# A change to a kernel

A Trainium2 kernel in raw Bass. Each change is traced through the code before it is run; then its result is given, and at the end why.

## The inputs

From the reference program:

~~~python
D_MODEL = 1024
BATCH = 1
SEQ = 1024
DEPTH = 1
HEAD_DIM_A = 128
KV_HEADS_A = 4
DILATED_GROUPS = ((128, 1), (512, 4), (2048, 16))
N_GROUPS_A = len(DILATED_GROUPS)
Q_HEADS_A = KV_HEADS_A * N_GROUPS_A
ROPE_THETA = 10000.0
GLA_HEADS = 4
GLA_DK = D_MODEL // 2 // GLA_HEADS
GLA_DV = D_MODEL // GLA_HEADS
GLA_LOWRANK = 16
GLA_GATE_TEMP = 16.0
GLA_CHUNK = 64
D_FF = -(-8 * D_MODEL // (3 * 256)) * 256
EPS = 1e-6
W_QA = Q_HEADS_A * HEAD_DIM_A
W_KA = KV_HEADS_A * HEAD_DIM_A
W_VA = KV_HEADS_A * HEAD_DIM_A
W_QB = GLA_HEADS * GLA_DK
W_KB = GLA_HEADS * GLA_DK
W_VB = GLA_HEADS * GLA_DV
W_RB = GLA_HEADS * GLA_DV
IN_SPLITS = (W_QA, W_KA, W_VA, W_QB, W_KB, W_VB, W_RB, GLA_LOWRANK, D_MODEL, D_MODEL)
D_IN = sum(IN_SPLITS)
D_OUT_A = W_VA
D_OUT_B = W_VB
kernel_name = "hybrid_dilated_attn_gla_swiglu"
_drawn_inputs = setup_inputs
def setup_inputs(seed: int = 0) -> dict:
    key = jax.random.key(seed)
    ks = jax.random.split(key, 20)
    f32 = jnp.float32
    def nrm(k, shape, scale):
        return jax.random.normal(k, shape, f32) * scale
    L = DEPTH
    return {
        "x": jax.random.normal(ks[0], (BATCH, SEQ, D_MODEL), f32),
        "positions": jax.random.randint(ks[1], (BATCH, 1), 0, 4096, dtype=jnp.int32)
                     + jnp.arange(SEQ, dtype=jnp.int32)[None, :],
        "norm1": 1.0 + nrm(ks[2], (L, D_MODEL), 0.05),
        "w_in": nrm(ks[3], (L, D_MODEL, D_IN), D_MODEL ** -0.5),
        "qn_a": 1.0 + nrm(ks[4], (L, HEAD_DIM_A), 0.05),
        "kn_a": 1.0 + nrm(ks[5], (L, HEAD_DIM_A), 0.05),
        "w_a_up": nrm(ks[6], (L, GLA_LOWRANK, W_KB), GLA_LOWRANK ** -0.5),
        "b_a": nrm(ks[7], (L, W_KB), 0.1),
        "gn_b": 1.0 + nrm(ks[8], (L, GLA_DV), 0.05),
        "w_proj_a": nrm(ks[9], (L, D_OUT_A, D_MODEL), D_OUT_A ** -0.5),
        "w_proj_b": nrm(ks[10], (L, D_OUT_B, D_MODEL), D_OUT_B ** -0.5),
        "w_out": nrm(ks[11], (L, D_MODEL, D_MODEL), 0.5 * D_MODEL ** -0.5),
        "norm2": 1.0 + nrm(ks[12], (L, D_MODEL), 0.05),
        "w_ffn_gate": nrm(ks[13], (L, D_MODEL, D_FF), D_MODEL ** -0.5),
        "w_ffn_up": nrm(ks[14], (L, D_MODEL, D_FF), D_MODEL ** -0.5),
        "w_ffn_down": nrm(ks[15], (L, D_FF, D_MODEL), 0.5 * D_FF ** -0.5),
    }
def setup_inputs(seed=0):
    import zlib
    import numpy as np
    out = dict(_drawn_inputs(seed))
    spreads = {}
    factors = {'norm1': 3.051,
     'qn_a': 8.0,
     'kn_a': 8.0,
     'w_a_up': 3.306,
     'b_a': 7.563,
     'gn_b': 7.083,
     'norm2': 2.828}
    for name, (base, spread) in spreads.items():
        noise = np.random.default_rng([zlib.crc32(name.encode()), seed]).standard_normal(out[name].shape)
        drawn = base * np.exp(spread * noise) if base else spread * noise
        out[name] = __import__('jax').numpy.asarray(drawn.astype(out[name].dtype))
    for name, factor in factors.items():
        out[name] = (out[name] * factor).astype(out[name].dtype)
    return out
~~~

## The kernel

This version passes the check below. Parts that the changes do not touch are left out, as marked.

~~~python
from contextlib import ExitStack
import concourse.bass as bass
from concourse import mybir
F32 = mybir.dt.float32
F32R = mybir.dt.float32r
I32 = mybir.dt.int32
ALU = mybir.AluOpType
ACT = mybir.ActivationFunctionType
AX = mybir.AxisListType
P = 128
HALF = 512
NEG = -1.0e30
# ... lines 13 to 18 left out
def decoder_layer(nc, x_d, pos_d, norm1_d, w_in_d, qn_d, kn_d, w_up_d, b_a_d, gn_d, w_pa_d, w_pb_d,
                  w_out_d, norm2_d, w_fg_d, w_fu_d, w_fd_d, inv_freq_d, out_d):
    S, D = x_d.shape[1], x_d.shape[2]
    NT = S // P
    NK = D // P
    FF = w_fg_d.shape[2]
    LR = w_up_d.shape[1]
    H = 4
    NG = 3
    DV = gn_d.shape[1]
    W_Q, W_KV, W_B = NG * H * P, H * P, H * P
    C_K = W_Q
    C_V = C_K + W_KV
    C_QB = C_V + W_KV
    C_KB = C_QB + W_B
    C_VB = C_KB + W_B
# ... lines 35 to 38 left out
    EPS = 1e-6
    TEMP = 16.0
    assert S == 1024 and D == 1024 and DV == 256 and C_G + 2 * D == w_in_d.shape[2]
    TA, TB, TC = 9, 6, 6
    A0, B0, C0 = 0, H * TA, H * (TA + TB)
    NC_IT = D // (2 * P)
# ... lines 45 to 56 left out
    x_t = x_d[0].rearrange("(tt p) d -> p tt d", p=P)
# ... lines 58 to 64 left out
    def sem(name):
        return ctx.enter_context(nc.semaphore(name))
    def on(stack):
        def sb(name, shape, dt=F32):
            return stack.enter_context(nc.sbuf_tensor(name, shape, dt))
        return sb
    sb = on(ctx)
    act_hi = sb("act_hi", [P, NK, S], F32R)
    act_lo = sb("act_lo", [P, NK, S], F32R)
# ... lines 74 to 76 left out
    ident = sb("ident", [P, P])
    small = sb("small", [P, 128])
    gain1, gain2 = small[:, 0:8], small[:, 8:16]
    ssq, var, rstd = small[:, 16:24], small[:, 24:32], small[:, 32:40]
# ... lines 81 to 88 stand in the diff
        sin_t = sb("sin_t", [P, NT, 64])
        q_gain = sb("q_gain", [P, P])
        k_gain = sb("k_gain", [P, P])
        near = sb("near", [P, 2 * P])
        wide = sb("wide", [P, P])
        v_raw = sb("v_raw", [P, S])
        qk_raw = sb("qk_raw", [P, 2, HALF])
# ... lines 96 to 116 left out
    with ExitStack() as mem:
        sb = on(mem)
        hold = sb("hold", [P, NT * 64 * 2 + 4 * P + P])
        xin = sb("xin", [P, NT, D])
        junk = sb("junk", [P, D])
        ang = sb("ang", [P, NT, 64])
        tra = sb("tra", [P, NT, 64])
        trb = sb("trb", [P, NT, 64])
        red = sb("red", [P, NT, 64])
        posi = sb("posi", [P, NT], I32)
# ... lines 127 to 141 stand in the diff
        bcum = sb("bcum", [P, S])
        za = sb("za", [P, HALF])
        zm = sb("zm", [P, HALF])
        raw2 = sb("raw2", [P, 2, HALF])
        dbuf = sb("dbuf", [P, 8, 2 * P])
        fbuf = sb("fbuf", [P, 2, 8, 2 * P])
        qh = sb("qh", [P, S])
        elast = sb("elast", [P, 8])
        vtok = sb("vtok", [P, NT, DV])
# ... lines 151 to 159 left out
    with ExitStack() as mem:
        sb = on(mem)
        xk = sb("xk", [P, NT, D])
        oa_hi = sb("oa_hi", [P, H, S], F32R)
        oa_lo = sb("oa_lo", [P, H, S], F32R)
        y_hi = sb("y_hi", [P, 2, S], F32R)
        y_lo = sb("y_lo", [P, 2, S], F32R)
        gl = sb("gl", [P, 2, 2, HALF])
        ya = sb("ya", [P, HALF])
        yb = sb("yb", [P, HALF])
        yf = sb("yf", [P, 2, HALF])
# ... lines 171 to 178 stand in the diff
    banks = [*(b[:, :] for b in bank), lvl_ps[:, 0, :], lvl_ps[:, 1, :], bank7[:, :]]
    s_ps, pt_ps, o_ps = banks[2], banks[3], banks[4]
    x_ps = [banks[5], banks[6]]
    ok_ps = banks[7]
    bank3 = banks[3]
# ... lines 184 to 191 stand in the diff
    pos_step = sem("pos_step")
    sin_done = sem("sin_done")
    ssq_done, var_done, rstd_done, xn_done = sem("ssq_done"), sem("var_done"), sem("rstd_done"), sem("xn_done")
    nt_ready, nt_hi, nt_lo = sem("nt_ready"), sem("nt_hi"), sem("nt_lo")
    ab_hi_done, ab_lo_done = sem("ab_hi_done"), sem("ab_lo_done")
    ab_ready, ab_done = sem("ab_ready"), sem("ab_done")
    ab_in = sem("ab_in")
# ... lines 199 to 222 left out
    xk_in = sem("xk_in")
    gl_in = [sem("gl_in0"), sem("gl_in1")]
    sig_done = sem("sig_done")
    mix_ready, mix_step, y_done, yhi_done, ylo_done = (sem(n) for n in
                                                       ("mix_ready", "mix_step", "y_done", "yhi_done", "ylo_done"))
    down_ready, acc_done = sem("down_ready"), sem("acc_done")
    out_done = sem("out_done")
    block = ctx.enter_context(nc.Block())
    def enter_phase(eng, k):
        eng.wait_ge(phase_end, 4 * k)
    def alone(eng):
        eng.sem_inc(passed, 1)
    def leave_phase(eng):
        eng.drain().then_inc(phase_end, 1)
# ... lines 237 to 256 left out
    def tokens(t, g, n):
        if g == 0:
            return t[:, P * n:P * n + P]
        if g == 1:
            r, b = n // 2, n % 2
            return t[:, 4 * P * b + r:4 * P * b + r + 4 * P - 3:4]
# ... lines 263 to 270 stand in the diff
            if len(src.shape) == 3:
                dst = dst.rearrange("p (kt n) -> p kt n", n=P)
            sp.dma_start(dst, src).then_inc(raw_in[slot_of(k)], 16)
        def free(n):
            sp.wait_ge(lo_done, n - 2)
            alone(sp)
        def load_a(h, k):
            cols = [C_V + P * h, C_K + P * h, P * h, W_KV + P * h, 2 * W_KV + P * h,
# ... lines 279 to 289 left out
        with sp.Fori(0, H) as h:
            cols = [C_KB + P * h, C_QB + P * h, C_VB + DV * h, C_VB + DV * h + P,
# ... lines 292 to 314 left out
                    load(0, k, w_fd[bass.ds(2 * P * i + P * (k - 4), P), :])
        for tt in range(NT):
            sp.wait_ge(acc_done, 16 * (NC_IT + ND_IT - 1) + 2 * tt + 2)
            sp.dma_start(out_t[:, tt, :], xk[:, tt, :]).then_inc(out_done, 16)
# ... lines 319 to 357 stand in the diff
            for j in range(8):
                n = 8 * h + j
                pool.wait_ge(t1_var, n + 1)
                pool.tensor_tensor(qk_st[:, 2, j, :], qk_st[:, 1, j, :], mhalf[:, 0:4],
                                   ALU.pow).then_inc(t1_rstd, 1)
# ... lines 363 to 365 left out
                gain = k_gain if j < 2 else q_gain
                pool.tensor_tensor(qg[:, :, :], qn[:, :, :], gain[:, None, :].broadcast_to([P, 4, P]),
                                   ALU.mult).then_inc(t1_gain, 1)
# ... lines 369 to 371 left out
                pool.tensor_tensor(rs[:, :, 0:64], qg[:, :, 64:128], sin_b, ALU.mult).then_inc(t1_sin, 1)
                pool.tensor_tensor(rs[:, :, 64:128], qg[:, :, 0:64], sin_b, ALU.mult).then_inc(t1_sin, 1)
# ... lines 374 to 400 left out
            pool.tensor_tensor(wb[:, 0, :], wb[:, 0, :], wb[:, 1, :], ALU.add).then_inc(wb_sum, 1)
            pool.wait_ge(wb_sum, 2 * h + 1)
            pool.tensor_tensor(wb[:, 0, :], wb[:, 0, :], wb[:, 2, :], ALU.add).then_inc(wb_sum, 1)
# ... lines 404 to 413 left out
        for lv in range(7):
# ... lines 415 to 418 left out
            pool.affine_select(out=v[:, :, 1, :], in_=v[:, :, 1, :], compare_op=ALU.is_ge, fill=0.0, base=0,
                               pattern=[[-2 * m, nblk], [0, m]], channel_multiplier=1).then_inc(pool_const, 1)
        pool.affine_select(out=gmask[:, 7, :], in_=gmask[:, 7, :], compare_op=ALU.not_equal, fill=1.0, base=0,
                           pattern=[[-1, P]], channel_multiplier=1).then_inc(pool_const, 1)
        pool.wait_ge(pool_const, nm0 + 17)
        for lv in range(7):
            m = 64 >> lv
            v = gmask[:, lv, :].rearrange("p (n two m) -> p n two m", two=2, m=m)
            pool.affine_select(out=v[:, :, 1, :], in_=v[:, :, 1, :], compare_op=ALU.is_ge, fill=0.0, base=m - 1,
                               pattern=[[2 * m, P // (2 * m)], [0, m]], channel_multiplier=-1
                               ).then_inc(pool_const, 1)
        def pool_head(h, tail):
            def pool_d(p):
                for lv in range(8):
# ... lines 433 to 448 left out
                    else:
# ... lines 450 to 452 left out
                        pool.tensor_tensor(dv, ref, bv, ALU.subtract).then_inc(d_done, 2)
# ... lines 454 to 465 left out
        def pool_o(h, c):
            pool.wait_ge(o_var, 8 * h + c + 1)
            pool.tensor_tensor(ost[:, 2, c:c + 1], ost[:, 1, c:c + 1], mhalf[:, 0:1],
                               ALU.pow).then_inc(o_rstd, 1)
# ... lines 470 to 480 left out
        pool.wait_ge(ob_out, 16 * H)
        leave_phase(pool)
        enter_phase(pool, 3)
        for i in range(12):
            if i >= 8:
                pool.wait_ge(stage_lo, i - 7)
            src = oa_d[i] if i < H else ob_d[i - H]
            pool.dma_start(xk[:, i % 8, :], src).then_inc(stage_in[i % 8], 16)
        pool.wait_ge(stage_lo, 12)
        pool.dma_start(xk[:, :, :], x_t).then_inc(xk_in, 16)
        gd = gate_d.rearrange("(ab f) p t -> f p ab t", ab=2)
        with pool.Fori(0, NC_IT) as i:
            for w in range(4):
                f, xh = w // 2, w % 2
                pool.wait_ge(y_done, 4 * i if w < 2 else 4 * i + w - 1)
# ... lines 496 to 541 stand in the diff
            for s in range(2 * TA):
                k, xh = s // 2, s % 2
                if xh == 0:
                    act.wait_ge(st_ready, 2 * TA * h + 2 * k)
                    hi_tile(k + 2, 3 * h + (k + 2) // 3 + 1)
                act.wait_ge(st_ready, 2 * TA * h + s + 1)
                if k == 0:
                    act.wait_ge(vtr_ready, 6 * h)
                    dst = v_raw[:, HALF * xh:HALF * xh + HALF]
# ... lines 551 to 557 left out
                act.copy(dst, banks[xh]).then_inc(st_evac, 1)
                if k > 4:
                    act.wait_ge(st_evac, 2 * TA * h + s + 1)
                    act.dma_start(gate_d[bass.ds(4 * h + k - 5, 1)].rearrange("a p t -> (a p) t")
                                  [:, HALF * xh:HALF * xh + HALF], gbuf[:, xh, :]).then_inc(gate_out[xh], 16)
                for job in JOBS_A.get(s, []):
# ... lines 564 to 570 left out
                    elif job[0] == "a":
                        act.wait_ge(t1_ready, 8 * h + j + 1)
                        act.wait_ge(t1_ss, 8 * h + j)
                        act.activation(sq[:, :, :],
                                       x_ps[X_ORDER.index(job) % 2].rearrange("p (t d) -> p t d", d=P),
                                       ACT.Square).then_inc(t1_sq, 1)
# ... lines 577 to 613 left out
        def act_head(h, tail):
            base = 2 * B0 + 2 * TB * h
# ... lines 616 to 709 left out
        for i in range(12):
            act.wait_ge(stage_in[i % 8], 16 * (i // 8 + 1))
            dst = oa_hi[:, i, :] if i < H else act_hi[:, i - H, :]
            act.copy(dst, xk[:, i % 8, :]).then_inc(stage_hi, 1)
        def pair_loop(i, it0, first, turn0, last, fn):
            for k in range(TC):
                if k == 0:
                    act.wait_ge(down_ready, 16 * (it0 + i))
                elif k < 5:
                    act.wait_ge(mix_ready, 8 * (it0 + i) + 2 * k)
# ... lines 720 to 724 left out
        def hi_y(it, w):
            f, xh = w // 2, w % 2
            act.wait_ge(y_done, 4 * it + w + 1)
            act.wait_ge(down_ready, 16 * it)
            act.copy(y_hi[:, f, HALF * xh:HALF * xh + HALF], yf[:, xh, :]).then_inc(yhi_done, 1)
        with act.Fori(0, NC_IT) as i:
            def merge(k):
                if k in (0, 2):
                    for xh in range(2):
                        act.wait_ge(gl_in[xh], 16 * (2 * i + k // 2 + 1))
                        act.activation(gl[:, xh, :, :], gl[:, xh, :, :], ACT.Sigmoid).then_inc(sig_done, 1)
                if k in (1, 3):
# ... lines 737 to 748 stand in the diff
                if k in (0, 2):
                    for xh in range(2):
                        w = k + xh
                        act.wait_ge(mix_ready, 8 * it + 4 * (k // 2) + xh + 1)
                        act.wait_ge(y_done, 4 * it + (w - 1 if w >= 2 else 0))
                        act.activation(gl[:, xh, 0, :], banks[xh], ACT.Silu).then_inc(sig_done, 1)
# ... lines 755 to 757 left out
            pair_loop(i, NC_IT, D0, D0 // 3, last, silu)
# ... lines 759 to 761 left out
    @block.vector
    def _(dve):
        def lo_tile(n, k, width=1024):
# ... lines 765 to 791 stand in the diff
            ins.then_inc(pos_step, 1)
            dve.wait_ge(pos_step, steps[0])
        step(dve.tensor_copy(posf[:, :], posi[:, :]))
        step(dve.tensor_tensor(ang[:, :, :], posf[:, :, None].broadcast_to([P, NT, 64]),
                               invf[:, None, :].broadcast_to([P, NT, 64]), ALU.mult))
        for shift, t in ((0.0, tra), (0.25, trb)):
            tt_ = t[:, :, :]
            step(dve.tensor_scalar(tt_, ang[:, :, :], 1.0 / TWO_PI, shift, ALU.mult, ALU.add))
            step(dve.tensor_scalar(tt_, tt_, ROUND, -ROUND, ALU.add, ALU.add))
            r1 = red[:, :, :]
            step(dve.scalar_tensor_tensor(out=r1, in0=tt_, scalar=-PI_C1, in1=ang[:, :, :],
                                          op0=ALU.mult, op1=ALU.add))
            step(dve.scalar_tensor_tensor(out=r1, in0=tt_, scalar=-PI_C2, in1=r1, op0=ALU.mult, op1=ALU.add))
# ... lines 805 to 820 stand in the diff
            for s in range(2 * TA):
                k, xh = s // 2, s % 2
                if xh == 0:
                    lo_tile(TA * h + k + 2, k + 2)
                for job in JOBS_A.get(s, []):
                    j = int(job[1:])
                    if job[0] == "a":
# ... lines 828 to 830 left out
                        dve.tensor_reduce(qk_st[:, 0, j, :], sq[:, :, :], AX.X, ALU.add).then_inc(t1_ss, 1)
                        dve.wait_ge(t1_ss, n + 1)
                        dve.tensor_scalar(qk_st[:, 1, j, :], qk_st[:, 0, j, :], 1.0 / P, EPS,
                                          ALU.mult, ALU.add).then_inc(t1_var, 1)
                        dve.wait_ge(t1_rstd, n + 1)
                        dve.wait_ge(t1_gain, n)
                        dve.tensor_tensor(qn[:, :, :], ps, qk_st[:, 2, j, :, None].broadcast_to([P, 4, P]),
                                          ALU.mult).then_inc(t1_norm, 1)
# ... lines 839 to 841 left out
                        dve.tensor_tensor(rc[:, :, :].rearrange("p t (a f) -> p t a f", a=2),
                                          qg[:, :, :].rearrange("p t (a f) -> p t a f", a=2), cb,
                                          ALU.mult).then_inc(t1_cos, 1)
# ... lines 845 to 847 left out
                        dve.tensor_tensor(rot[:, j % 2, :, 0:64], rc[:, :, 0:64], rs[:, :, 0:64],
                                          ALU.subtract).then_inc(rot_done, 1)
                        dve.tensor_tensor(rot[:, j % 2, :, 64:128], rc[:, :, 64:128], rs[:, :, 64:128],
                                          ALU.add).then_inc(rot_done, 1)
# ... lines 852 to 925 left out
        def dve_head(h, tail):
            def dve_z(xh):
# ... lines 928 to 937 left out
                for c in range(4):
                    cols = slice(HALF * xh + P * c, HALF * xh + P * c + P)
                    dve.tensor_tensor_scan(bcum[:, cols], zm[:, P * c:P * c + P], za[:, P * c:P * c + P], 0.0,
                                           ALU.add, ALU.subtract).then_inc(b_done, 1)
            def dve_f(p):
                cols = slice(2 * P * p, 2 * P * p + 2 * P)
# ... lines 944 to 989 left out
        def dve_m(h, c):
# ... lines 991 to 994 left out
            else:
                dve.wait_ge(state_done, n)
                dve.wait_ge(el_done, 4 * h + c // 2 + 1)
                dve.scalar_tensor_tensor(out=state[:, (c + 1) % 2, :], in0=state[:, c % 2, :],
                                         scalar=elast[:, c:c + 1], in1=ok_ps[:, DV:2 * DV],
                                         op0=ALU.mult, op1=ALU.add).then_inc(state_done, 1)
            dve.tensor_scalar(ost[:, 1, c:c + 1], ost[:, 0, c:c + 1], 1.0 / DV, EPS,
                              ALU.mult, ALU.add).then_inc(o_var, 1)
        def dve_gate(h):
            dve.wait_ge(g_done, h + 1)
            for j in range(4):
# ... lines 1006 to 1008 left out
                dve.scalar_tensor_tensor(out=t, in0=t, scalar=gn[:, e:e + 1],
                                         in1=g_t[:, e, HALF * xh:HALF * xh + HALF], op0=ALU.mult,
                                         op1=ALU.mult).then_inc(ob_gated, 1)
# ... lines 1012 to 1014 left out
        for kind, j in rest_b():
            if kind == "m":
                dve_m(H - 1, j)
        dve_gate(H - 1)
        leave_phase(dve)
        enter_phase(dve, 3)
        for i in range(12):
            dve.wait_ge(stage_hi, i + 1)
            hi, lo = (oa_hi[:, i, :], oa_lo[:, i, :]) if i < H else (act_hi[:, i - H, :], act_lo[:, i - H, :])
# ... lines 1024 to 1035 stand in the diff
                                          y_hi[:, f, HALF * xh:HALF * xh + HALF].bitcast(F32),
# ... lines 1037 to 1049 stand in the diff
                dve.wait_ge(mix_ready, 8 * i + 4 * f + xh + 3)
                dve.wait_ge(sig_done, 4 * i + w + 1)
                dve.wait_ge(y_done, 4 * i + w)
                dve.wait_ge(yhi_done, 4 * i + (w - 1 if w >= 2 else 0))
                dve.wait_ge(ylo_done, 4 * i + (w - 1 if w >= 2 else 0))
                dve.tensor_tensor(ya[:, :], banks[xh], gl[:, xh, 0, :], ALU.mult).then_inc(mix_step, 1)
                dve.tensor_tensor(yb[:, :], banks[2 + xh], gl[:, xh, 1, :], ALU.mult).then_inc(mix_step, 1)
# ... lines 1057 to 1067 stand in the diff
                f, xh = w // 2, w % 2
                dve.wait_ge(mix_ready, 8 * it + 4 * f + xh + 3)
                dve.wait_ge(sig_done, 4 * it + w + 1)
                dve.wait_ge(yhi_done, 4 * it + (w - 1 if w >= 2 else 0))
                dve.wait_ge(ylo_done, 4 * it + (w - 1 if w >= 2 else 0))
                dve.tensor_tensor(yf[:, xh, :], banks[2 + xh], gl[:, xh, 0, :], ALU.mult).then_inc(y_done, 1)
            finish_pair(it, D0 + TC * i, last, swiglu)
# ... lines 1075 to 1078 left out
    def _(pe):
        def three(ps, lhs_hi, lhs_lo, rhs_hi, rhs_lo, first, last):
            pe.matmul(ps, lhs_hi, rhs_hi, start=first, stop=False)
            pe.matmul(ps, lhs_hi, rhs_lo, start=False, stop=False)
            return pe.matmul(ps, lhs_lo, rhs_hi, start=False, stop=last)
        def stream(ps, k, hi, lo, xh, kts=NK):
            for kt in range(kts):
                cols = slice(P * kt, P * kt + P)
                t = slice(HALF * xh, HALF * xh + HALF)
                mm = three(ps, w_hi[:, slot_of(k), cols], w_lo[:, slot_of(k), cols],
                           hi[:, kt, t], lo[:, kt, t], kt == 0, kt == kts - 1)
            return mm
        def norm_turn(j, xt):
# ... lines 1092 to 1116 stand in the diff
                if at < 2:
                    pe.wait_ge(t2_evac, 8 * h)
                else:
                    kind, j = X_ORDER[at - 2][0], int(X_ORDER[at - 2][1:])
# ... lines 1121 to 1123 left out
                        pe.wait_ge(t1_norm, 8 * h + j + 1)
                    else:
                        pe.wait_ge(t2_evac, 8 * h + j + 1)
                return x_ps[at % 2]
# ... lines 1128 to 1133 stand in the diff
                if b in need:
                    pe.wait_ge(t2_evac, 8 * h + need[b])
                for i in range(2):
                    g, n, prev = unit(b, i)
# ... lines 1138 to 1146 left out
                    mm = pe.matmul(o if prev else o[:, P:], q, kk, start=True, stop=True)
                mm.then_inc(s_ready, 1)
            def pe_t(b):
# ... lines 1150 to 1153 left out
                for i in range(2):
                    _, _, prev = unit(b, i)
                    for kb in range(0 if prev else 1, 2):
                        at = P * (2 * i + kb)
                        mm = pe.transpose(pt_ps[:, at:at + P], sm[:, b % 2, i, P * kb:P * kb + P], ident[:, :])
                mm.then_inc(pt_ready, 1)
            def pe_pv(b):
# ... lines 1161 to 1164 left out
                for i in range(2):
# ... lines 1166 to 1170 left out
                    mm = pe.matmul(o, vt[:, u, :], pt[:, b % 2, i, 1, :], start=not prev, stop=True)
                mm.then_inc(pv_ready, 1)
            for s in range(2 * TA):
# ... lines 1174 to 1177 left out
                stream(banks[xh], k, act_hi, act_lo, xh).then_inc(st_ready, 1)
                for job in JOBS_A.get(s, []):
                    j = int(job[1:])
                    if job[0] == "v":
                        ps = x_bank(job)
                        pe.wait_ge(st_evac, 2 * TA * h + (1 if j == 0 else 2))
                        for i in range(4):
                            u = 4 * j + i
                            mm = pe.transpose(ps[:, P * i:P * i + P], tokens(v_raw[:, :], u // 8, u % 8), ident[:, :])
                        mm.then_inc(vtr_ready, 1)
                    elif job[0] == "a":
                        ps = x_bank(job)
                        pe.wait_ge(st_evac, 2 * TA * h + j + 3)
                        for i in range(4):
                            mm = pe.transpose(ps[:, P * i:P * i + P], qk_raw[:, j % 2, P * i:P * i + P], ident[:, :])
                        mm.then_inc(t1_ready, 1)
                    elif job[0] == "b":
                        ps = x_bank(job)
                        pe.wait_ge(rot_done, 16 * h + 2 * j + 2)
                        for i in range(4):
                            mm = pe.transpose(ps[:, P * i:P * i + P], rot[:, j % 2, i, :], ident[:, :])
# ... lines 1199 to 1212 left out
        def pe_head(h, tail):
            base = 2 * B0 + 2 * TB * h
# ... lines 1215 to 1222 left out
            def pe_v(j):
# ... lines 1224 to 1228 left out
                for i in range(4):
                    mm = pe.transpose(bank3[:, P * i:P * i + P], raw2[:, j % 2, P * i:P * i + P], ident[:, :])
                mm.then_inc(vb_ready, 1)
            def pe_l(c):
                p, cols = c // 2, slice(P * (c % 2), P * (c % 2) + P)
# ... lines 1234 to 1262 left out
        def pe_m(h, c):
            n = 8 * h + c
            p, cols = c // 2, slice(P * (c % 2), P * (c % 2) + P)
# ... lines 1266 to 1275 left out
        def pe_t(h, c):
# ... lines 1277 to 1279 left out
            for e in range(2):
                mm = pe.transpose(bank3[:, P * e:P * e + P], obn[:, c % 2, P * e:P * e + P], ident[:, :])
            mm.then_inc(obt_ready, 1)
# ... lines 1283 to 1289 left out
        def pair(it, n0, src_a, src_b, kts_a):
            for k in range(4):
                f = k // 2
                pe.wait_ge(lo_done, n0 + k + 1)
                for xh in range(2):
                    w = 2 * f + xh
                    if k % 2 == 0:
                        pe.wait_ge(y_done, 4 * it + (w - 1 if w >= 2 else 0))
                        stream(banks[xh], k, *src_a, xh, kts_a).then_inc(mix_ready, 1)
                    else:
                        stream(banks[2 + xh], k, *src_b, xh).then_inc(mix_ready, 1)
            pe.wait_ge(lo_done, n0 + TC)
            for d in range(16):
                tt, nh = d // 2, d % 2
                if d % 8 == 0:
                    pe.wait_ge(ylo_done, 4 * it + 3 + d // 8)
                pe.wait_ge(acc_done, 16 * it + (d - 3 if d >= 4 else 0))
                cols = slice(P * tt, P * tt + P)
                for kt in range(2):
                    out = slice(HALF * nh, HALF * nh + HALF)
                    mm = three(banks[4 + d % 4], y_hi[:, kt, cols], y_lo[:, kt, cols],
                               w_hi[:, slot_of(4 + kt), out], w_lo[:, slot_of(4 + kt), out], kt == 0, kt == 1)
                mm.then_inc(down_ready, 1)
# ... lines 1313 to 1323 stand in the diff
    ctx.close()
_INS = ["x", "positions", "norm1", "w_in", "qn_a", "kn_a", "w_a_up", "b_a", "gn_b", "w_proj_a", "w_proj_b",
        "w_out", "norm2", "w_ffn_gate", "w_ffn_up", "w_ffn_down"]
def kernel(**inputs):
# ... lines 1328 to 1339 left out
~~~

## The check

Each version is built for the chip and then run in the instruction-level simulator with its race detector on. The run must end, and the outputs must be finite and agree with the reference within bounds. A version can fail by a data race, a semaphore race, a deadlock, NaN or inf, wrong values, a read of memory that it has not written, or a refusal by the build. The simulator fills memory that was never written with NaN and refuses most reads of bytes that still belong to an earlier tile.

## Change 1, to the kernel above

~~~diff
--- before.py
+++ after.py
@@ -81,8 +81,8 @@
     b_a = small[:, 40:44]
     gn = small[:, 44:46]
     mhalf = small[:, 48:56]
-    w_up = sb("w_up", [LR, H * P])
-    ab_t = sb("ab_t", [LR, S])
+    w_up = sb("w_up", [2 * LR, H * P])
+    ab_t = sb("ab_t", [2 * LR, S])
     with ExitStack() as mem:
         sb = on(mem)
         cos_t = sb("cos_t", [P, NT, 64])
@@ -127,15 +127,14 @@
         posf = sb("posf", [P, NT])
         invf = sb("invf", [P, 64])
         ab_raw = sb("ab_raw", [P, NK, LR])
-        ab_hi = sb("ab_hi", [P, NK, LR], F32R)
-        ab_lo = sb("ab_lo", [P, NK, LR], F32R)
+        ab_w = sb("ab_w", [P, NK, 2 * LR], F32R)
         pari = sb("pari", [P, P], I32)
         parj = sb("parj", [P, P], I32)
         parf = sb("parf", [P, P])
     with ExitStack() as mem:
         sb = on(mem)
         gmask = sb("gmask", [P, LV, P])
-        w_up_h = sb("w_up_h", [LR, P])
+        w_up_h = sb("w_up_h", [2 * LR, P])
         b_a_h = sb("b_a_h", [P, 1])
         kf = sb("kf", [P, S])
         qf = sb("qf", [P, S])
@@ -171,8 +170,7 @@
     with ExitStack() as mem:
         sb = on(mem)
         hold2 = sb("hold2", [P, NT, D])
-        xn = sb("xn", [P, 4, D])
-        junk2 = sb("junk2", [P, D])
+        xn = sb("xn", [P, NT, D])
     bank = [ctx.enter_context(nc.psum_tensor(f"bank{i}", [P, HALF], F32)) for i in range(5)]
     lvl_ps = ctx.enter_context(nc.psum_tensor("lvl_ps", [P, 2, HALF], F32))
     bank7 = ctx.enter_context(nc.psum_tensor("bank7", [P, HALF], F32))
@@ -184,8 +182,8 @@
     phase_end = sem("phase_end")
     raw_in = [sem(f"raw_in{i}") for i in range(3)]
     hi_done, lo_done = sem("hi_done"), sem("lo_done")
-    x_in = [sem(f"x_in{i}") for i in range(4)]
-    const_in = sem("const_in")
+    x_in = [sem(f"x_in{i}") for i in range(NT)]
+    gain_in, pos_in, const_in = sem("gain_in"), sem("pos_in"), sem("const_in")
     passed = sem("passed")
     pool_const = sem("pool_const")
     par_done = sem("par_done")
@@ -263,8 +261,8 @@
         return t[:, n:n + 8 * P - 7:8]
     @block.sync
     def _(sp):
-        for i in range(4):
-            sp.dma_start(xin[:, 2 * i:2 * i + 2, :], x_t[:, 2 * i:2 * i + 2, :]).then_inc(x_in[i], 16)
+        for i in range(NT):
+            sp.dma_start(xin[:, i, :], x_t[:, i, :]).then_inc(x_in[i], 16)
         sp.dma_start(ab_raw[:, :, :], w_in[:, :, C_AB:C_AB + LR]).then_inc(ab_in, 16)
         def load(n, k, src, parts=None):
             dst = w_raw[:, slot_of(k), :] if parts is None else w_raw[:, slot_of(k), 0:parts]
@@ -319,39 +317,46 @@
         sp.wait_ge(out_done, 16 * NT)
     @block.gpsimd
     def _(pool):
+        pool.dma_start(gain1, norm1_d[0].rearrange("(kt p) -> p kt", p=P),
+                       allow_slow_non_contiguous=True).then_inc(gain_in, 16)
+        pool.memset(ident[:, :], 0.0).then_inc(pool_const, 1)
+        pool.wait_ge(pool_const, 1)
+        pool.affine_select(out=ident[:, :], in_=ident[:, :], compare_op=ALU.not_equal, fill=1.0, base=0,
+                           pattern=[[-1, P]], channel_multiplier=1).then_inc(pool_const, 1)
+        pool.memset(mhalf, -0.5).then_inc(pool_const, 1)
         pool.dma_start(posi[:, :], pos_d[0].rearrange("(tt p) -> p tt", p=P),
-                       allow_slow_non_contiguous=True).then_inc(const_in, 16)
-        pool.dma_start(invf[:, :], inv_freq_d[:].partition_broadcast(P)).then_inc(const_in, 16)
-        pool.dma_start(gain1, norm1_d[0].rearrange("(kt p) -> p kt", p=P),
-                       allow_slow_non_contiguous=True).then_inc(const_in, 16)
+                       allow_slow_non_contiguous=True).then_inc(pos_in, 16)
+        pool.dma_start(invf[:, :], inv_freq_d[:].partition_broadcast(P)).then_inc(pos_in, 16)
+        def norm_rstd(j, size):
+            for i in range(NT // size):
+                cols = slice(size * i, size * i + size)
+                pool.wait_ge(var_done, NT * j + size * i + size)
+                pool.tensor_tensor(rstd[:, cols], var[:, cols], mhalf[:, 0:size],
+                                   ALU.pow).then_inc(rstd_done, size)
+        pool.wait_ge(pool_const, 3)
+        norm_rstd(0, 1)
+        pool.memset(near[:, :], 0.0).then_inc(pool_const, 1)
+        pool.iota(pari[:, :], pattern=[[1, P]], base=P, channel_multiplier=-1).then_inc(pool_const, 1)
+        pool.wait_ge(pool_const, 4)
+        pool.affine_select(out=near[:, :], in_=near[:, :], compare_op=ALU.is_ge, fill=NEG, base=0,
+                           pattern=[[1, 2 * P]], channel_multiplier=-1).then_inc(pool_const, 1)
+        pool.dma_start(k_gain[:, :], kn_d[0].partition_broadcast(P)).then_inc(const_in, 16)
+        pool.dma_start(q_gain[:, :], qn_d[0].partition_broadcast(P)).then_inc(const_in, 16)
+        pool.wait_ge(pool_const, 6)
+        pool.affine_select(out=near[:, :], in_=near[:, :], compare_op=ALU.is_ge, fill=NEG, base=P,
+                           pattern=[[-1, 2 * P]], channel_multiplier=1).then_inc(pool_const, 1)
         pool.dma_start(gain2, norm2_d[0].rearrange("(kt p) -> p kt", p=P),
                        allow_slow_non_contiguous=True).then_inc(const_in, 16)
         pool.dma_start(b_a, b_a_d[0].rearrange("(h p) -> p h", p=P),
                        allow_slow_non_contiguous=True).then_inc(const_in, 16)
         pool.dma_start(gn, gn_d[0].rearrange("(e p) -> p e", p=P),
                        allow_slow_non_contiguous=True).then_inc(const_in, 16)
-        pool.dma_start(q_gain[:, :], qn_d[0].partition_broadcast(P)).then_inc(const_in, 16)
-        pool.dma_start(k_gain[:, :], kn_d[0].partition_broadcast(P)).then_inc(const_in, 16)
-        pool.dma_start(w_up[:, :], w_up_d[0]).then_inc(const_in, 16)
-        pool.memset(ident[:, :], 0.0).then_inc(pool_const, 1)
-        pool.memset(mhalf, -0.5).then_inc(pool_const, 1)
-        pool.memset(near[:, :], 0.0).then_inc(pool_const, 1)
-        pool.iota(pari[:, :], pattern=[[1, P]], base=P, channel_multiplier=-1).then_inc(pool_const, 1)
-        pool.wait_ge(pool_const, 4)
-        pool.affine_select(out=ident[:, :], in_=ident[:, :], compare_op=ALU.not_equal, fill=1.0, base=0,
-                           pattern=[[-1, P]], channel_multiplier=1).then_inc(pool_const, 1)
-        pool.affine_select(out=near[:, :], in_=near[:, :], compare_op=ALU.is_ge, fill=NEG, base=0,
-                           pattern=[[1, 2 * P]], channel_multiplier=-1).then_inc(pool_const, 1)
-        pool.wait_ge(pool_const, 6)
-        pool.affine_select(out=near[:, :], in_=near[:, :], compare_op=ALU.is_ge, fill=NEG, base=P,
-                           pattern=[[-1, 2 * P]], channel_multiplier=1).then_inc(pool_const, 1)
+        for i in range(2):
+            pool.dma_start(w_up[LR * i:LR * i + LR, :], w_up_d[0]).then_inc(const_in, 16)
         pool.wait_ge(par_done, 2)
         pool.affine_select(out=wide[:, :], in_=parf[:, :], compare_op=ALU.is_ge, fill=NEG, base=0,
                            pattern=[[-1, P]], channel_multiplier=1).then_inc(pool_const, 1)
-        for i in range(4):
-            pool.wait_ge(var_done, i + 1)
-            pool.tensor_tensor(rstd[:, 2 * i:2 * i + 2], var[:, 2 * i:2 * i + 2], mhalf[:, 0:2],
-                               ALU.pow).then_inc(rstd_done, 1)
+        pool.wait_ge(const_in, 16 * 7)
         leave_phase(pool)
         enter_phase(pool, 1)
         with pool.Fori(0, H) as h:
@@ -496,46 +501,48 @@
                 alone(pool)
                 src = gd[bass.ds(2 * i + f, 1)].rearrange("a p ab t -> (a p) ab t")
                 pool.dma_start(gl[:, xh, :, :], src[:, :, HALF * xh:HALF * xh + HALF]).then_inc(gl_in[xh], 16)
-        leave_phase(pool)
-        enter_phase(pool, 4)
-        for i in range(4):
-            pool.wait_ge(var_done, 4 + i + 1)
-            pool.tensor_tensor(rstd[:, 2 * i:2 * i + 2], var[:, 2 * i:2 * i + 2], mhalf[:, 0:2],
-                               ALU.pow).then_inc(rstd_done, 1)
-        leave_phase(pool)
+        norm_rstd(1, 4)
     @block.scalar
     def _(act):
         def hi_tile(k, turn, width=1024):
             act.wait_ge(raw_in[slot_of(k)], 16 * turn)
             act.copy(w_hi[:, slot_of(k), 0:width], w_raw[:, slot_of(k), 0:width]).then_inc(hi_done, 1)
         def norm_hi(j, xt, gain, jk):
-            for tt in range(NT):
-                n = 8 * j + tt
-                if j == 0 and tt % 2 == 0:
-                    act.wait_ge(x_in[tt // 2], 16)
-                if n % 8:
-                    act.wait_ge(ssq_done, n)
-                act.activation(jk[:, :], xt[:, tt, :], ACT.Square,
+            def square(tt):
+                n = NT * j + tt
+                if j == 0:
+                    act.wait_ge(x_in[tt], 16)
+                    if n:
+                        act.wait_ge(ssq_done, n)
+                else:
+                    act.wait_ge(acc_done, 16 * (NC_IT - 1) + 2 * tt + 2)
+                act.activation(jk(tt), xt[:, tt, :], ACT.Square,
                                accum_out=ssq[:, tt:tt + 1]).then_inc(ssq_done, 1)
+            for tt in range(4):
+                square(tt)
             for g in range(2 * NK):
                 xh, kt = g // NK, g % NK
+                if g % 2 == 0 and g < NK:
+                    square(4 + g // 2)
+                if g == 0 and j == 0:
+                    act.wait_ge(gain_in, 16)
                 act.wait_ge(nt_ready, 16 * j + g + 1)
                 act.activation(act_hi[:, kt, HALF * xh:HALF * xh + HALF], banks[g % 8], ACT.Copy,
                                scale=gain[:, kt:kt + 1]).then_inc(nt_hi, 1)
+        act.preload_act_table_set("natural_log_exp_and_others")
+        norm_hi(0, xin, gain1, lambda tt: junk[:, :])
+        act.wait_ge(ab_in, 16)
+        act.copy(ab_w[:, :, 0:LR], ab_raw[:, :, :]).then_inc(ab_hi_done, 1)
+        hi_tile(0, 1)
+        hi_tile(1, 1)
         act.wait_ge(pos_step, 9)
         act.activation(sin_t[:, :, :], tra[:, :, :], ACT.Sin).then_inc(sin_done, 1)
         act.wait_ge(pos_step, 16)
         act.activation(cos_t[:, :, :], trb[:, :, :], ACT.Sin).then_inc(sin_done, 1)
         act.preload_act_table_set("natural_log_exp_and_others")
-        act.wait_ge(const_in, 16 * 9)
-        norm_hi(0, xin, gain1, junk)
-        act.wait_ge(ab_in, 16)
-        act.copy(ab_hi[:, :, :], ab_raw[:, :, :]).then_inc(ab_hi_done, 1)
-        hi_tile(0, 1)
-        hi_tile(1, 1)
         act.wait_ge(ab_ready, 2)
-        act.copy(ab_t[:, 0:HALF], banks[0][0:LR, :]).then_inc(ab_done, 1)
-        act.copy(ab_t[:, HALF:S], banks[1][0:LR, :]).then_inc(ab_done, 1)
+        act.copy(ab_t[:, 0:HALF], banks[2][0:2 * LR, :]).then_inc(ab_done, 1)
+        act.copy(ab_t[:, HALF:S], banks[3][0:2 * LR, :]).then_inc(ab_done, 1)
         leave_phase(act)
         enter_phase(act, 1)
         with act.Fori(0, H) as h:
@@ -737,12 +744,8 @@
                     hi_y(i, k - 1)
                     hi_y(i, k)
             pair_loop(i, 0, C0, C0 // 3, False, merge)
-        leave_phase(act)
-        enter_phase(act, 4)
-        act.wait_ge(acc_done, 16 * NC_IT)
-        norm_hi(1, xk, gain2, junk2)
-        leave_phase(act)
-        enter_phase(act, 5)
+        act.wait_ge(mix_ready, 8 * NC_IT)
+        norm_hi(1, xk, gain2, lambda tt: xn[:, tt, :])
         def ffn(i, last):
             it = NC_IT + i
             def silu(k):
@@ -765,27 +768,39 @@
             dve.wait_ge(hi_done, n + 1)
             dve.tensor_tensor(w_lo[:, slot_of(k), 0:width], w_raw[:, slot_of(k), 0:width],
                               w_hi[:, slot_of(k), 0:width].bitcast(F32), ALU.subtract).then_inc(lo_done, 1)
-        def norm_lo(j, xt, xo, gain):
-            for i in range(4):
-                dve.wait_ge(ssq_done, 8 * j + 2 * i + 2)
-                dve.tensor_scalar(var[:, 2 * i:2 * i + 2], ssq[:, 2 * i:2 * i + 2], 1.0 / D, EPS,
-                                  ALU.mult, ALU.add).then_inc(var_done, 1)
-            for xh in range(2):
-                if xh and j:
-                    dve.wait_ge(nt_ready, 16 * j + NK)
-                for tt in range(4 * xh, 4 * xh + 4):
-                    if tt % 2 == 0:
-                        dve.wait_ge(rstd_done, 4 * j + tt // 2 + 1)
-                    dve.tensor_scalar(xo[:, tt % xo.shape[1], :], xt[:, tt, :], rstd[:, tt:tt + 1], None,
-                                      ALU.mult).then_inc(xn_done, 1)
-                for kt in range(NK):
-                    g = NK * xh + kt
-                    dve.wait_ge(nt_hi, 16 * j + g + 1)
-                    hs = act_hi[:, kt, HALF * xh:HALF * xh + HALF].bitcast(F32)
-                    dve.scalar_tensor_tensor(out=act_lo[:, kt, HALF * xh:HALF * xh + HALF], in0=banks[g % 8],
-                                             scalar=gain[:, kt:kt + 1], in1=hs, op0=ALU.mult,
-                                             op1=ALU.subtract).then_inc(nt_lo, 1)
-        dve.wait_ge(const_in, 16 * 9)
+        def norm_lo(j, xt, xo, gain, size):
+            def variance(i):
+                cols = slice(size * i, size * i + size)
+                dve.wait_ge(ssq_done, NT * j + size * i + size)
+                dve.tensor_scalar(var[:, cols], ssq[:, cols], 1.0 / D, EPS,
+                                  ALU.mult, ALU.add).then_inc(var_done, size)
+            def normed(tt):
+                if size == 1:
+                    variance(tt)
+                dve.wait_ge(rstd_done, NT * j + size * (tt // size) + size)
+                dve.tensor_scalar(xo[:, tt, :], xt[:, tt, :], rstd[:, tt:tt + 1], None,
+                                  ALU.mult).then_inc(xn_done, 1)
+            if size > 1:
+                for i in range(NT // size):
+                    variance(i)
+            for tt in range(4):
+                normed(tt)
+            for g in range(2 * NK):
+                xh, kt = g // NK, g % NK
+                if g % 2 == 0 and g < NK:
+                    normed(4 + g // 2)
+                dve.wait_ge(nt_hi, 16 * j + g + 1)
+                hs = act_hi[:, kt, HALF * xh:HALF * xh + HALF].bitcast(F32)
+                dve.scalar_tensor_tensor(out=act_lo[:, kt, HALF * xh:HALF * xh + HALF], in0=banks[g % 8],
+                                         scalar=gain[:, kt:kt + 1], in1=hs, op0=ALU.mult,
+                                         op1=ALU.subtract).then_inc(nt_lo, 1)
+        norm_lo(0, xin, xin, gain1, 1)
+        dve.wait_ge(ab_hi_done, 1)
+        dve.tensor_tensor(ab_w[:, :, LR:2 * LR], ab_raw[:, :, :], ab_w[:, :, 0:LR].bitcast(F32),
+                          ALU.subtract).then_inc(ab_lo_done, 1)
+        lo_tile(0, 0)
+        lo_tile(1, 1)
+        dve.wait_ge(pos_in, 16 * 2)
         steps = [0]
         def step(ins):
             steps[0] += 1
@@ -805,16 +820,10 @@
             step(dve.scalar_tensor_tensor(out=r1, in0=tt_, scalar=-PI_C3, in1=r1, op0=ALU.mult, op1=ALU.add))
             step(dve.tensor_scalar(tt_, r1, shift * TWO_PI, PI_SAFE, ALU.add, ALU.min))
             step(dve.tensor_scalar(tt_, tt_, -PI_SAFE, None, ALU.max))
-        dve.wait_ge(pool_const, 4)
+        dve.wait_ge(pool_const, 5)
         dve.tensor_scalar(parj[:, :], pari[:, :], 1, None, ALU.bitwise_and).then_inc(par_done, 1)
         dve.wait_ge(par_done, 1)
         dve.tensor_scalar(parf[:, :], parj[:, :], NEG, None, ALU.mult).then_inc(par_done, 1)
-        norm_lo(0, xin, xin, gain1)
-        dve.wait_ge(ab_hi_done, 1)
-        dve.tensor_tensor(ab_lo[:, :, :], ab_raw[:, :, :], ab_hi[:, :, :].bitcast(F32),
-                          ALU.subtract).then_inc(ab_lo_done, 1)
-        lo_tile(0, 0)
-        lo_tile(1, 1)
         leave_phase(dve)
         enter_phase(dve, 1)
         with dve.Fori(0, H) as h:
@@ -1024,12 +1033,11 @@
             dve.tensor_tensor(lo, xk[:, i % 8, :], hi.bitcast(F32), ALU.subtract).then_inc(stage_lo, 1)
         def finish_pair(it, n0, last, make_y):
             for k in range(TC):
-                if not (last and k >= 4):
+                if k != 4 and not (last and k == 5):
                     lo_tile(n0 + k + 2, k + 2)
                 if k in (1, 3):
                     for w in (k - 1, k):
                         make_y(w)
-                    for w in (k - 1, k):
                         f, xh = w // 2, w % 2
                         dve.wait_ge(yhi_done, 4 * it + w + 1)
                         dve.tensor_tensor(y_lo[:, f, HALF * xh:HALF * xh + HALF], yf[:, xh, :],
@@ -1037,13 +1045,15 @@
                                           ALU.subtract).then_inc(ylo_done, 1)
                 if k == 4:
                     for d in range(16):
+                        if d == 4 and not last:
+                            lo_tile(n0 + k + 2, k + 2)
                         tt, nh = d // 2, d % 2
                         dve.wait_ge(down_ready, 16 * it + d + 1)
                         t = xk[:, tt, HALF * nh:HALF * nh + HALF]
                         if d == 0:
                             dve.wait_ge(acc_done, 16 * it)
+                            dve.wait_ge(xk_in, 16)
                         dve.tensor_tensor(t, banks[4 + d % 4], t, ALU.add).then_inc(acc_done, 1)
-        dve.wait_ge(xk_in, 16)
         with dve.Fori(0, NC_IT) as i:
             def merge(w):
                 f, xh = w // 2, w % 2
@@ -1057,11 +1067,7 @@
                 dve.wait_ge(mix_step, 8 * i + 2 * w + 2)
                 dve.tensor_tensor(yf[:, xh, :], ya[:, :], yb[:, :], ALU.add).then_inc(y_done, 1)
             finish_pair(i, C0 + TC * i, False, merge)
-        leave_phase(dve)
-        enter_phase(dve, 4)
-        norm_lo(1, xk, xn, gain2)
-        leave_phase(dve)
-        enter_phase(dve, 5)
+        norm_lo(1, xk, xn, gain2, 4)
         def ffn(i, last):
             it = NC_IT + i
             def swiglu(w):
@@ -1092,25 +1098,29 @@
             for g in range(2 * NK):
                 xh, kt = g // NK, g % NK
                 pe.wait_ge(xn_done, 8 * j + 4 * xh + 4)
+                if j and g == 0:
+                    pe.wait_ge(y_done, 4 * NC_IT)
+                if j and g == 4:
+                    pe.wait_ge(acc_done, 16 * NC_IT)
                 if g >= 8:
                     pe.wait_ge(nt_lo, 16 * j + g - 7)
                 for i in range(4):
                     tt = 4 * xh + i
                     mm = pe.transpose(banks[g % 8][:, P * i:P * i + P],
-                                      xt[:, tt % xt.shape[1], P * kt:P * kt + P], ident[:, :])
+                                      xt[:, tt, P * kt:P * kt + P], ident[:, :])
                 mm.then_inc(nt_ready, 1)
-        pe.wait_ge(pool_const, 5)
+        pe.wait_ge(pool_const, 2)
         norm_turn(0, xin)
         pe.wait_ge(nt_lo, 16)
         pe.wait_ge(ab_lo_done, 1)
         for xh in range(2):
+            t = slice(HALF * xh, HALF * xh + HALF)
             for kt in range(NK):
-                t = slice(HALF * xh, HALF * xh + HALF)
-                mm = three(banks[xh][0:LR, :], ab_hi[:, kt, :], ab_lo[:, kt, :], act_hi[:, kt, t],
-                           act_lo[:, kt, t], kt == 0, kt == NK - 1)
+                pe.matmul(banks[2 + xh][0:2 * LR, :], ab_w[:, kt, :], act_hi[:, kt, t], start=(kt == 0), stop=False)
+                mm = pe.matmul(banks[2 + xh][0:2 * LR, :], ab_w[:, kt, :], act_lo[:, kt, t], start=False,
+                               stop=(kt == NK - 1))
             mm.then_inc(ab_ready, 1)
         leave_phase(pe)
-        enter_phase(pe, 1)
         with pe.Fori(0, H) as h:
             def x_bank(job):
                 at = X_ORDER.index(job)
@@ -1128,6 +1138,7 @@
             def pe_s(b):
                 if b == 0:
                     pe.wait_ge(neg_max, NB * h)
+                    pe.wait_ge(ab_done, 2)
                 else:
                     pe.wait_ge(neg_max, NB * h + b)
                 need = {0: 3, 2: 4, 4: 6, 8: 8}
@@ -1313,11 +1324,7 @@
         pe.wait_ge(stage_lo, 12)
         with pe.Fori(0, NC_IT) as i:
             pair(i, C0 + TC * i, (oa_hi, oa_lo), (act_hi, act_lo), H)
-        leave_phase(pe)
-        enter_phase(pe, 4)
         norm_turn(1, xn)
-        leave_phase(pe)
-        enter_phase(pe, 5)
         pe.wait_ge(nt_lo, 32)
         with pe.Fori(0, ND_IT) as i:
             pair(NC_IT + i, D0 + TC * i, (act_hi, act_lo), (act_hi, act_lo), NK)
~~~

### Trace

1. The hunks, in order:
 - `w_up`, `ab_t` go from LR=16 to 2*LR=32 partitions.
 - `ab_hi`/`ab_lo` become one `ab_w` [P, NK, 32]; `w_up_h` becomes 32 partitions.
 - `xn` becomes [P, NT, D]; `junk2` goes.
 - `x_in` becomes 8 semaphores; `const_in` splits into `gain_in`, `pos_in`, `const_in`.
 - SP: eight loads of `xin`, one per token tile.
 - Pool: constants reordered, `norm_rstd(j, size)` added, phase 4 removed.
 - ACT: `norm_hi` interleaves squares 4 to 7 with the copies; order changed; `ab_t` comes from banks 2 and 3; phases 4 and 5 removed.
 - DVE: `norm_lo(..., size)` rewritten; parity waits for `pool_const` 5; `finish_pair` reordered; `xk_in` wait moved; phases 4 and 5 removed.
 - PE: new waits in `norm_turn`; `ab` product as two matmuls into banks 2 and 3; `enter_phase(pe, 1)`, phases 4 and 5 removed; `pe_s(0)` waits `ab_done`.

2. Pool constants. Increments of `pool_const` in order: ident memset 1, ident select 2, mhalf 3, near memset 4, iota 5, near selects 6 and 7, wide 8. PE's `wait_ge(pool_const, 2)` covers ident, `norm_rstd` follows a wait for 3, and DVE's 5 covers `pari`. The total of 8 equals the old total, so `nm0` offsets need not move. `const_in` counts k_gain, q_gain, gain2, b_a, gn and two halves of w_up: 7, matching `16 * 7`. `gain1` is on its own semaphore, awaited by ACT at g=0; DVE reads it only after `nt_hi`, which follows that wait.

3. First norm, j=0, size 1. ACT does squares 0 to 3, each behind `x_in[tt]`. DVE `normed(0)` calls `variance(0)`, which needs `ssq_done` 1, then `rstd_done` 1 from Pool after `var_done` 1. Trip 3 needs `ssq_done` 4, already issued. PE needs `xn_done` 4 for g=0. ACT at g=0 does square(4), then waits `nt_ready` 1: PE can supply it from tiles 0 to 3. DVE's `normed(4)` at g=0 needs `ssq_done` 5, given by square(4). At g=6 ACT does square(7) after copies 0 to 5, and DVE's `normed(7)` needs `ssq_done` 8. At g=8 PE needs `xn_done` 8 and `nt_lo` 1. The last trip g=15 follows the same chain. This turn runs through.

4. The `ab` product. ACT writes columns 0:16 of `ab_w`, DVE writes 16:32 after `ab_hi_done`, and PE waits `ab_lo_done` and `nt_lo` 16. Rows 0:16 of the output hold hi times (hi + lo), rows 16:32 lo times (hi + lo). With `w_up` stored twice, contraction over 32 partitions sums both. Banks 2 and 3 were last used by g=10 and 11, released by `nt_lo` 16. The copy into `w_up_h` is in lines left out.

5. Can PE enter phase 1 too soon? Its removed wait would have covered ACT's read of banks 2 and 3 and the overlaid memory. `s_ps` is bank 2 and `pt_ps` bank 3; `pe.wait_ge(ab_done, 2)` in `pe_s(0)` precedes both uses. The streams use banks 0 and 1, no longer read for `ab`. Transposes read `v_raw` and `qk_raw`, which ACT writes after its own `enter_phase(act, 1)`. Some stream waits are left out.

6. `finish_pair`. DVE now makes y(0), waits `yhi_done` 1, writes y_lo, then y(1). ACT's `hi_y` needs only `y_done` and `down_ready`, so y(0) releases it. `lo_tile(n0 + 6, 6)` moves inside d==4; PE gets to d=6 on `acc_done` up to d-3, and the tile's release is on `mix_ready` 8*(it)+8 in `pair_loop`. No cycle is visible. The `xk_in` wait stands before the first accumulate.

7. Second norm: removed phase barriers. `xn` is 8*1024*4 = 32768 bytes after `hold2`, covering exactly `oa_hi` (16384) and `oa_lo` (16384). ACT now writes `xn` as the Square dump. Could PE still be reading `oa_hi`? `act.wait_ge(mix_ready, 8 * NC_IT)` = 32 follows all streams of the four merge trips, so the reads are finished. `xk` reads wait `acc_done` 48 + 2*tt + 2. PE's bank guards are `y_done` 16 at g=0 and `acc_done` 64 at g=4.

8. Does the interleaving that worked in step 3 also work with size 4? Values on entry: `ssq_done` 8, `var_done` 8, `rstd_done` 8, `xn_done` 8, `nt_ready` 16.
 - ACT: squares 0 to 3 bring `ssq_done` to 12. At g=0, `if g % 2 == 0 and g < NK: square(4 + g // 2)` gives square(4): 13. Then `act.wait_ge(nt_ready, 16 * j + g + 1)` waits for 17. Squares 5, 6 and 7 stand at g=2, 4 and 6, behind it.
 - PE: g=0 waits `xn_done` 8*1 + 4 = 12 before giving `nt_ready` 17.
 - DVE: `if size > 1: for i in range(NT // size): variance(i)` runs before any `normed`. variance(0) waits `ssq_done` 8 + 0 + 4 = 12, met. variance(1) waits 8 + 4 + 4 = 16.

9. Can 16 be reached otherwise? `ssq_done` is incremented in the printed code only by `square`, once each. It stays at 13 until ACT passes its wait for 17. That needs PE, which needs `xn_done` 12, which stands after variance(1) in DVE's program order. Pool cannot help: it can serve the first half's rstd at `var_done` 12, but DVE has no `normed` issued. The cycle is ACT on `nt_ready`, PE on `xn_done`, DVE on `ssq_done`, and back to ACT.

10. Remaining places. Pool's `norm_rstd(1, 4)` would wait `var_done` 16 for ever too, and SP waits on later `acc_done`. Removing phases 4 and 5 leaves no printed wait on their `phase_end` counts. The stack that holds `xk` still ends at `yf`, well beyond `xn`, so space is unchanged there.

11. Weighing: the early hunks close by the lines quoted, with a few unseen waits. The cycle in step 8 depends on no timing: once the merges end, every schedule arrives with `ssq_done` at 13 and DVE waiting for 16. The forecast is a deadlock at the start of the second norm.

Verdict before the run: it deadlocks (chance of passing: 3 in 100).

### Result

The version deadlocked.

~~~text
DeadlockException: Deadlock detected!
simulate(): machine quiescent with 17 timeline(s) still parked — deadlock:
  Core 0: PE waits for DVE, DVE waits for ACT, ACT waits for PE.
  The program has branches, so an instruction said to be still to come may never run.
  Core 0: PE is stuck at I-6805 (EventSemaphore, just before kernel.py:1109): xn_done (Sem125) is 8 and must be >= 12. DVE I-3965 (TensorScalarPtr, kernel.py:781) would add 1, but comes 2 instructions after I-3962, where DVE is stuck; 7 more ins
~~~

## Trying a fix

Step 8 found this fault: PE is parked on `xn_done`, 8 against 12. The `normed` that would add 1 stands after I-3962, where DVE is stuck; by step 8 that is variance(1)'s wait for `ssq_done` 16. The message is cut after "7 more ins".

~~~diff
--- before.py
+++ after.py
@@ -776,12 +776,9 @@
                                   ALU.mult, ALU.add).then_inc(var_done, size)
             def normed(tt):
-                if size == 1:
-                    variance(tt)
+                if tt % size == 0:
+                    variance(tt // size)
                 dve.wait_ge(rstd_done, NT * j + size * (tt // size) + size)
                 dve.tensor_scalar(xo[:, tt, :], xt[:, tt, :], rstd[:, tt:tt + 1], None,
                                   ALU.mult).then_inc(xn_done, 1)
-            if size > 1:
-                for i in range(NT // size):
-                    variance(i)
             for tt in range(4):
                 normed(tt)
~~~

With size 4, variance(0) needs `ssq_done` 12 and lets DVE raise `xn_done` to 12. PE then serves g=0 to 7 without DVE, so ACT reaches square(7) and variance(1) gets its 16. Size 1 is unchanged, and the increments of `var_done` still total 8 per norm. The ordering of `xn` rewrites rests on the same `ssq_done` waits. What remains is a second fault in the unrun tail, where the barriers of phases 4 and 5 are gone. Chance of passing: 86 in 100.

The patched version passed the check.

The run confirms the cure and shows no second fault in the tail; the patched version was not run on a chip. The squares stay interleaved. The second variance now follows `normed(3)`, and that gives up nothing: it needs square(7), which ACT issues only after copies that already need the first four scalings. Pool's waits for 12 and then 16 already fit; no other printed place needs mending.

## Why change 1 failed

The rule comes from the code: an engine cannot pass a wait when an increment it still needs stands behind another engine's wait that can be met, directly or through a third engine, only by work after the first wait. The first norm escapes because `size` 1 takes each variance inside `normed`. Before the change ACT issued all eight squares before any copy, which protected DVE's up-front variances. A chip would hang too: the counts cannot be met on any schedule, and the Trainium skill's page on hangs lists unsatisfiable semaphore waits as a usual cause.

The trace in hindsight. Steps 8 and 9 decided it, and both hold.

Step 6 puts the limit too low in "PE gets to d=6": when DVE reaches `if d == 4`, four adds are issued, and d=7 needs only 7 - 3 = 4, so PE can get to d=7. Its absence of a cycle still holds.

Steps 4, 5 and 6 rested partly on left-out lines: the copy into `w_up_h`, some stream waits, and parts of `pair_loop`. The pass of the patched version settles those doubts, and those on the removed phase barriers and the `xn` overlay in step 7, as far as the simulator goes. The stuck Pool wait of step 10 follows from the same cycle. Its "SP waits on later `acc_done`" is unsupported: SP's weight loads stand before those waits and their code is partly left out, so SP is probably held earlier, at a `lo_done` wait of `free`.

To carry over. When one helper serves two turns with different batch sizes and its producer is spread between waits, run each turn by hand: every increment that a batched consumer needs before its first output must come before the producer's first wait that depends on that output, directly or through another engine.
